# A change to a kernel

A Trainium2 kernel in Tile for eight cores. Each change is traced through the code before it is run; then its result is given, and at the end why.

## The inputs

From the reference program:

~~~python
D_MODEL = 2048
BATCH = 1
SEQ = 256
DEPTH = 1
ATTN_WIDTH = D_MODEL // 2
HEAD_DIM = 64
N_DIFF_HEADS = ATTN_WIDTH // (2 * HEAD_DIM)
SSM_WIDTH = D_MODEL // 2
SSM_GROUP = 16
N_SSM_GROUPS = SSM_WIDTH // SSM_GROUP
SSM_STATE = 64
D_FF = -(-8 * D_MODEL // (3 * 256)) * 256
IN_COLS = 3 * ATTN_WIDTH + SSM_WIDTH + 2 * D_MODEL
Q_BLOCK = 128
EPS = 1e-6
DT_MIN = 1e-3
DT_MAX = 1e-1
NEG_INF = -1e30
kernel_name = "hybrid_diffattn_s5_gated_block"
_first_inputs = setup_float32
_narrow_inputs = setup_float32
~~~

The reference program's inputs, by name, type and shape, before any split over the cores:

~~~text
x: bfloat16 [1, 256, 2048]
w_in: bfloat16 [1, 2048, 8192]
lambda_q1: bfloat16 [1, 64]
lambda_k1: bfloat16 [1, 64]
lambda_q2: bfloat16 [1, 64]
lambda_k2: bfloat16 [1, 64]
subln_w: bfloat16 [1, 128]
ssm_a_re: bfloat16 [1, 64, 64]
ssm_a_im: bfloat16 [1, 64, 64]
ssm_log_dt: bfloat16 [1, 64]
ssm_b_re: bfloat16 [1, 64, 64, 16]
ssm_b_im: bfloat16 [1, 64, 64, 16]
ssm_c_re: bfloat16 [1, 64, 16, 64]
ssm_c_im: bfloat16 [1, 64, 16, 64]
ssm_d: bfloat16 [1, 64, 16]
w_glu: bfloat16 [1, 1024, 1024]
b_glu: bfloat16 [1, 1024]
w_attn_branch: bfloat16 [1, 1024, 2048]
w_ssm_branch: bfloat16 [1, 1024, 2048]
w_out: bfloat16 [1, 2048, 2048]
norm_mix_pre: bfloat16 [1, 2048]
norm_mix_post: bfloat16 [1, 2048]
w_ffn_gate: bfloat16 [1, 2048, 5632]
w_ffn_up: bfloat16 [1, 2048, 5632]
w_ffn_down: bfloat16 [1, 5632, 2048]
norm_ffn_pre: bfloat16 [1, 2048]
norm_ffn_post: bfloat16 [1, 2048]
~~~

## The kernel

This version passes the check below. Parts that the changes do not touch are left out, as marked.

~~~python
import math
from concourse import mybir
import concourse.bass as bass
BF = mybir.dt.bfloat16
F32 = mybir.dt.float32
I32 = mybir.dt.int32
ALU = mybir.AluOpType
ACT = mybir.ActivationFunctionType
AX = mybir.AxisListType
CORES = ("core_a", "core_b", "hbm")
D = 2048
EPS = 1e-6
LAM_INIT = 0.8 - 0.6 * math.exp(-0.3 * 0)
TWO_PI = 6.2831845
MAGIC = 12582912.0
GROUPS = [list(range(8))]
def input_shard_spec():
    last = (None, None, CORES)
    return {
        "w_glu": last,
        "w_attn_branch": last,
        "w_ssm_branch": last,
        "w_out": last,
        "w_ffn_gate": last,
        "w_ffn_up": last,
        "w_ffn_down": (None, CORES, None),
        "b_glu": (None, CORES),
        "norm_mix_post": (None, CORES),
        "norm_ffn_post": (None, CORES),
        "ssm_a_re": (None, CORES, None),
        "ssm_a_im": (None, CORES, None),
        "ssm_log_dt": (None, CORES),
        "ssm_b_re": (None, CORES, None, None),
        "ssm_b_im": (None, CORES, None, None),
        "ssm_c_re": (None, CORES, None, None),
        "ssm_c_im": (None, CORES, None, None),
        "ssm_d": (None, CORES, None),
    }
def kernel(tc, ins, outs):
    nc = tc.nc
    V, S, G, T = nc.vector, nc.scalar, nc.gpsimd, nc.tensor
    sync_dep = mybir.DependencyInfo(mybir.DependencyClass.Sync, mybir.DependencyReason.DATA)
    E_ = mybir.EngineType
    with tc.sbuf_pool(name="sb", bufs=1) as sb, tc.psum_pool(name="ps", bufs=1) as ps, \
# ... lines 45 to 47 left out
        def sbt(shape, dt, name, **kw):
            return cur[0].tile(shape, dt, name=name, **kw)
        def mm():
            return ps.tile([128, 512], F32, name="mm", bufs=6)
        def trp(shape, dt):
            return ps.tile(shape, dt, name="tr", bufs=2)
        x_tok = sbt([128, 2, D], BF, "x_tok")
        ev_s = sbt([128, 8, 2], F32, "ev_s")
        ev_ya = sbt([128, 8, 256], BF, "ev_ya")
        ev_yst = sbt([128, 1048], F32, "ev_yst")
        ev_ys = ev_yst[:, 0:1024].bitcast(BF).rearrange("p (r t) -> p r t", r=8)
        ev_ygt = sbt([128, 1032], F32, "ev_ygt")
        ev_yg = ev_ygt[:, 0:1024].bitcast(BF).rearrange("p (r t) -> p r t", r=8)
        ev_mt = sbt([128, 2064], F32, "ev_mt")
        xuT = sbt([128, 16, 256], BF, "xuT")
        ev_ht = sbt([128, 2064], F32, "ev_ht")
        ev_h = ev_ht[:].rearrange("p (r f) -> p r f", r=8)
        ev_f = [ev_ya[:], ev_yg]
        ev_m = [ev_mt[:, 1024 * a:1024 * a + 1024].bitcast(BF).rearrange("p (r f) -> p r f", r=8) for a in range(2)]
        ev_o = [t[:, 0:1032].rearrange("p (r f) -> p r f", r=8) for t in (ev_yst, ev_ygt)]
        ev_w = [ev_mt[:, 1032 * a:1032 * a + 1032].rearrange("p (r f) -> p r f", r=8) for a in range(2)]
        shared = [ev_s, ev_ya, ev_yst, ev_ygt, ev_mt, ev_ht]
        vec_n = sbt([17, 128], BF, "vec_n")
        vec_s = sbt([12, 128], BF, "vec_s")
        vec_l = sbt([22, 128], BF, "vec_l")
        prep_cm = tc.sbuf_pool(name="prep", bufs=1)
        prep = prep_cm.__enter__()
        def pt(shape, dt, name, **kw):
            return prep.tile(shape, dt, name=name, **kw)
        xo_sb = sbt([128, 2, 256], BF, "xo_sb")
        b_sb = pt([128, 2, 4, 16], BF, "b_sb")
        c_nat = pt([128, 2, 64], BF, "c_nat")
        q, sm = nc.scalar, nc.sync
        xv = ins["x"][0].rearrange("(a p) c -> p a c", p=128)
        def xload(n):
            sm.dma_start(out=x_tok[:, :, 512 * n:512 * n + 512], in_=xv[:, :, 512 * n:512 * n + 512])
        xload(0)
        q.dma_start(out=vec_s[8:12, :].rearrange("i (g p) -> i g p", g=2),
                    in_=ins["ssm_log_dt"][0].rearrange("(i g o) -> i g o", g=2, o=1).to_broadcast([4, 2, 64]))
        sm.dma_start(out=vec_s[0:4, :], in_=ins["ssm_a_re"][0].rearrange("(i g) p -> i (g p)", i=4))
        sm.dma_start(out=vec_s[4:8, :], in_=ins["ssm_a_im"][0].rearrange("(i g) p -> i (g p)", i=4))
# ... lines 89 to 95 left out
        sm.dma_start(out=xo_sb[:], in_=xv[:, :, bass.ds(pid * 256, 256)])
# ... lines 97 to 101 left out
        def wload(out, in_, win=6):
            d = nc.sync.dma_start(out=out, in_=in_)
            if len(wq) >= win:
                tc.add_manual_dep(d.ins, wq[-win].ins.name, sync_dep, reason="window")
            wq.append(d)
            return d
        def gload(out, in_, after, win=3):
            d = wload(out, in_, win)
            tc.add_manual_dep(d.ins, after.ins.name, sync_dep, reason="gate")
            return d
        w_in = sbt([128, 16 * 1024], BF, "w_in", tag="big")
        win = ins["w_in"][0].rearrange("(k p) c -> p k c", p=128)
        def wpart(k0, n):
            return w_in[:, 16 * k0:16 * (k0 + n)].rearrange("p (k c) -> p k c", c=n)
        w_s, w_q, w_k, w_v = (wpart(128 * i, 128) for i in range(4))
        w_ga, w_gs = wpart(512, 256), wpart(768, 256)
        def inload(t, base, n, after=None, **kw):
            for k in range(0, 16, 8):
                src = win[:, k:k + 8, bass.ds(pid * n + base, n)]
                if after is not None:
                    gload(t[:, k:k + 8, :], src, after, **kw)
                else:
                    wload(t[:, k:k + 8, :], src, **kw)
        inload(w_s, 3072, 128)
        ident = sbt([128, 128], BF, "ident")
        ident_f = sbt([128, 128], F32, "ident_f")
        G.memset(ident_f[:], 0.0)
        G.affine_select(out=ident_f[:], in_=ident_f[:], compare_op=ALU.not_equal, fill=1.0, base=0, pattern=[[-1, 128]], channel_multiplier=1)
        G.dma_start(out=vec_n[0:16, :], in_=ins["norm_mix_pre"][0].rearrange("(k p) -> k p", p=128))
        for ri, nm in enumerate(("ssm_c_re", "ssm_c_im")):
            G.dma_start(out=c_nat[:, ri, :], in_=ins[nm][0].rearrange("g h p -> (g h) p"))
        with tc.collective(replica_groups=GROUPS, shared_outs=[t[:] for t in shared], sems=13) as cc:
            ones_f = sbt([1, 128], F32, "ones_f")
            cmask = sbt([128, 128], BF, "cmask")
            zrow = sbt([128, 512], BF, "zrow")
            kk = sbt([128, 41], F32, "kk")
            G.iota(kk[:, 0:9], pattern=[[1, 9]], base=0, channel_multiplier=0, allow_small_or_imprecise_dtypes=True)
            G.iota(kk[:, 9:41], pattern=[[8, 32]], base=0, channel_multiplier=0, allow_small_or_imprecise_dtypes=True)
            mhalf = sbt([128, 4], F32, "mhalf")
            G.memset(mhalf[:], -0.5)
# ... lines 142 to 145 left out
            hpi = sbt([128, 1], F32, "hpi")
            V.memset(hpi[:], math.pi / 2)
            V.memset(zrow[:], 0.0)
            V.memset(ones_f[:], 1.0)
# ... lines 150 to 156 left out
            V.memset(Pexp[:], 0.0)
            def rsq(o, i):
                G.tensor_tensor(o, i, mhalf[:, 0:o.shape[1]], ALU.pow)
            def cols(vec, n, name):
                p = trp([128, 64], BF)
                T.transpose(p[:, 0:n], vec[:], ident[0:n, 0:n])
                o = sbt([128, n], F32, name)
                V.tensor_copy(o[:], p[:, 0:n])
                return o
            sem = list(cc.sems)
            def gather(dst, src, s, pat="R p f -> S p R f"):
                cc.remote_dma_broadcast_einops(dst, src, remote_sem=s, repeat=pat)
                cc.wait_inc(s, 16, acquire=[dst])
            sq = sbt([128, 2], F32, "sq")
            jx = pt([128, 256], BF, "jx")
            def xtr(n):
                p = ps.tile([128, 4, 256], BF, name="mm", bufs=6)
                for j in range(4):
                    for a in range(2):
                        T.transpose(p[:, j, 128 * a:128 * a + 128], x_tok[:, a, 512 * n + 128 * j:512 * n + 128 * j + 128], ident[:])
                return p
            def xev(p, *ks):
                for k in ks:
                    V.tensor_scalar(xuT[:, k], p[:, k % 4], npre[:, k:k + 1], None, ALU.mult)
            def xev_a(p, *ks):
                for k in ks:
                    S.activation(xuT[:, k], p[:, k % 4], ACT.Copy, scale=npre[:, k:k + 1])
# ... lines 184 to 259 left out
            def warmup(n):
                for i in range(n):
                    T.matmul(wps[:], zrow[:, 0:128], zrow[:], start=True, stop=True)
# ... lines 263 to 291 left out
            V.tensor_add(fp[:, 1], fA[:, 1], fB[:, 0])
            def cmul(eng, o, coef, k0, rr, val, vr):
                eng.tensor_tensor(o[:], coef[:, rr, k0:k0 + 8, :].unsqueeze(3).to_broadcast([128, 8, 4, 16]),
                                  val[:, vr].unsqueeze(1).to_broadcast([128, 8, 4, 16]), ALU.mult)
            def c4(nm):
                return prep.tile([128, 8, 4, 16], F32, name=nm, bufs=2)
# ... lines 298 to 313 left out
            for g in range(2):
                G.tensor_tensor(Qexp[hs_[g], 0, 1:9, :, g, :], QA0[hs_[g]], QB0[hs_[g]], ALU.subtract)
            def proj(w, c0, n=128):
                p = mm()
                for k in range(16):
                    T.matmul(p[0:n, 0:256], w[:, k, c0:c0 + n], xuT[:, k, :], start=(k == 0), stop=(k == 15))
                return p
            def rowbc(col, p):
                T.matmul(p, col.to_broadcast([128, 128]), ident_f[:], start=True, stop=True)
            Pt = pt([128, 2, 8, 128], BF, "Pt")
            def pexp_t(r):
                pp = ps.tile([128, 8, 128], BF, name="mm", bufs=6)
                for k in range(8):
                    T.transpose(pp[:, k, :], Pexp[:, r, k].rearrange("p i g h -> p (i g h)"), ident[:])
                return pp
# ... lines 329 to 379 left out
            def vproj(a):
                pvv = mm()
                for k in range(16):
                    T.matmul(pvv[:, 0:128], xuT[:, k, 128 * a:128 * a + 128], w_v[:, k, :], start=(k == 0), stop=(k == 15))
                S.activation(v_sb[:, a], pvv[:, 0:128], ACT.Copy, scale=r0[:, a:a + 1])
# ... lines 385 to 389 left out
            def both(t):
                return rot[:, t].unsqueeze(1).to_broadcast([128, 2, 4, 32])
# ... lines 392 to 402 left out
            V.tensor_mul(kT[:], pk[:, 0:256], r0b[:])
            yp = mm()
            ypv = yp[:, 0:256].rearrange("p (c t) -> p c t", t=8)
            uv = u[:].rearrange("p (c t) -> p c t", t=8)
            for k in range(8):
                T.matmul(ypv[:, :, k:8], Kexp[:, k, :], uv[:, :, 0:8 - k], start=(k == 0), stop=True, skip_group_check=True)
            for t in range(8):
                for i in range(4):
                    for r in range(2):
                        T.matmul(ypv[32 * i:32 * i + 32, 1:32, t], Qexp[:, r, t + 1, i].rearrange("p g h -> p (g h)"),
                                 st[:, r, i, 0:31], start=False, stop=True, tile_position=(0, 32 * i), skip_group_check=True)
            ys2 = sbt([128, 256], BF, "ys2")
            gq = sbt([128, 256], F32, "gq")
            prep_cm.__exit__(None, None, None)
            late_cm = tc.sbuf_pool(name="late", bufs=1, reuse_waits="tile")
            sb = late_cm.__enter__()
            cur[0] = sb
            wfp_row = sbt([128, 256], BF, "wfp_row")
            w_ab = sbt([128, 8, 256], BF, "w_ab")
            w_sb = sbt([128, 8, 256], BF, "w_sb")
            w_o = sbt([128, 16, 256], BF, "w_o")
            yh = sbt([128, 256], F32, "yh")
            def scores(a):
                nk = 128 * (a + 1)
                sps = []
                for c in range(2):
                    sp = mm()
                    sl = slice(64 * c, 64 * c + 64)
                    T.matmul(sp[:, 0:nk], qT[sl, 128 * a:128 * a + 128], kT[sl, 0:nk], start=True, stop=True)
                    T.matmul(sp[:, 128 * a:nk], ident[:], cmask[:], start=False, stop=True, skip_group_check=True)
                    sps.append(sp)
                return sps
            def rmax(a, sps):
                nk = 128 * (a + 1)
                mx = sb.tile([128, 2], F32, name="mx", bufs=2)
                for c in range(2):
                    V.tensor_reduce(out=mx[:, c:c + 1], in_=sps[c][:, 0:nk], axis=AX.X, op=ALU.max, negate=True)
                return mx
            def sexp(a, sps, mx):
                nk = 128 * (a + 1)
                sm_ = sb.tile([128, 2], F32, name="sm", bufs=2)
                pe = []
                for c in range(2):
                    e = sb.tile([128, 256], F32, name="pexp", bufs=4)
                    S.activation(e[:, 0:nk], sps[c][:, 0:nk], ACT.Exp, bias=mx[:, c:c + 1], accum_out=sm_[:, c:c + 1])
                    pe.append(e)
                return pe, sm_
            def combine(a, pe, sm_):
                nk = 128 * (a + 1)
                rr = sb.tile([128, 2], F32, name="rr", bufs=2)
                V.reciprocal(rr[:], sm_[:])
                V.tensor_scalar(pe[1][:, 0:nk], pe[1][:, 0:nk], rr[:, 1:2], nlb[:], ALU.mult, ALU.mult)
                am = sb.tile([128, 256], BF, name="am", bufs=2)
                V.scalar_tensor_tensor(am[:, 0:nk], pe[0][:, 0:nk], rr[:, 0:1], pe[1][:, 0:nk], ALU.mult, ALU.add)
                return am
            def amt(a, am):
                aT = sb.tile([128, 2, 128], BF, name="aT", bufs=2)
                tp = trp([128, 2, 128], BF)
                for b in range(a + 1):
                    T.transpose(tp[:, b], am[:, 128 * b:128 * b + 128], ident[:])
                V.tensor_copy(aT[:, 0:a + 1], tp[:, 0:a + 1])
                return aT
            def pv(a, aT, ss):
                op = mm()
                for b in range(a + 1):
                    T.matmul(op[:, 0:128], aT[:, b], v_sb[:, b], start=(b == 0), stop=(b == a))
                jk = sb.tile([128, 256], F32, name="jk", bufs=1)
                S.activation(jk[:, 0:128], op[:, 0:128], ACT.Square, accum_out=ss[:, a:a + 1])
                return op
            def ynorm(op, ss):
                yn = sb.tile([128, 128], BF, name="yn", bufs=2)
                V.tensor_scalar(yn[:], op[:, 0:128], ss, None, ALU.mult)
                return yn
            yT = sbt([128, 256], BF, "yT")
            def yfin(a, yn):
                tp = trp([128, 128], BF)
                T.transpose(tp[:], yn[:], ident[:])
                return V.tensor_scalar(yT[:, 128 * a:128 * a + 128], tp[:], sub2[:], None, ALU.mult)
            zin = sb.tile([128, 16, 256], BF, name="zin")
            ones_b = sb.tile([128, 1], BF, name="ones_b")
            V.memset(ones_b[:], 1.0)
            def xn(n, eng=None):
                p = xtr(n)
                for j in range(4):
                    k = 4 * n + j
                    if eng is None:
                        S.activation(zin[:, k], p[:, j], ACT.Copy, scale=npf[:, k:k + 1])
                    else:
                        eng.tensor_scalar(zin[:, k], p[:, j], npf[:, k:k + 1], None, ALU.mult)
            sga = sbt([128, 2, 256], F32, "sga")
            sgs = sbt([128, 2, 256], F32, "sgs")
            def gate_mm(w, j, a):
                p = mm()
                ts = slice(128 * a, 128 * a + 128)
                for k in range(16):
                    T.matmul(p[:, 0:128], w[:, k, 128 * j:128 * j + 128], xuT[:, k, ts], start=(k == 0), stop=(k == 15))
                return p
            def gate_ev(s_t, j, a, p):
                ts = slice(128 * a, 128 * a + 128)
                V.tensor_mul(s_t[:, j, ts], p[:, 0:128], r0b[:, ts])
                S.activation(s_t[:, j, ts], s_t[:, j, ts], ACT.Tanh, scale=0.5)
# ... lines 504 to 506 left out
            GC, GS = 0.044715, math.sqrt(2.0 / math.pi)
            S.activation(gq[:], yp[:, 0:256], ACT.Square)
            V.scalar_tensor_tensor(gq[:], gq[:], 1.0 / GC, yp[:, 0:256], ALU.add, ALU.mult)
            lp = sb.tile([1, 2, 64], F32, name="lp")
            V.tensor_mul(lp[:], lamv[:, 0:4:2, :], lamv[:, 1:4:2, :])
            S.activation(gq[:], gq[:], ACT.Tanh, scale=GC * GS)
            ls = sb.tile([1, 2], F32, name="ls")
# ... lines 514 to 519 left out
            le = sb.tile([1, 2], F32, name="le")
            S.activation(le[:], ls[:], ACT.Exp)
            e1m = rmax(1, s1)
            nlam = sb.tile([1, 1], F32, name="nlam")
# ... lines 524 to 534 left out
            hbg = sb.tile([128, 1], F32, name="hbg")
            V.tensor_scalar(hbg[:], bglu, 0.5, None, ALU.mult)
            sub2 = sb.tile([128, 1], F32, name="sub2")
# ... lines 538 to 549 left out
            ss = sb.tile([128, 2], F32, name="ss")
# ... lines 551 to 554 left out
            gather(ev_yg, yg[:], sem[2])
            gload(w_ab[:], ins["w_attn_branch"][0].rearrange("(k p) c -> p k c", p=128), yg_i)
            V.tensor_scalar(ss[:], ss[:], 1.0 / 128, EPS, ALU.mult, ALU.add)
            rsq(ss[:], ss[:])
            gA = gate_mm(w_ga, 0, 0)
            xn(0)
            yn0 = ynorm(o0, ss[:, 0:1])
            yn1 = ynorm(o1, ss[:, 1:2])
            yfin(0, yn0)
            ya_i = yfin(1, yn1)
            gather(ev_ya[:], yT[:], sem[3])
            gate_ev(sga, 0, 0, gA)
            gate_ev(sga, 1, 0, gate_mm(w_ga, 1, 0))
            wov = ins["w_out"][0].rearrange("(k p) c -> p k c", p=128)
            gload(w_o[:, 0:8], wov[:, 0:8], ya_i)
            wload(w_o[:, 8:16], wov[:, 8:16], win=3)
            sm.dma_start(out=wfp_row[:], in_=ins["norm_ffn_post"][0:1, :].to_broadcast([128, 256]))
            for j in range(2):
                gate_ev(sgs, j, 0, gate_mm(w_gs, j, 0))
            xn(1)
            w_gu = sbt([128, 16, 1472], BF, "w_gu")
            wgv = ins["w_ffn_gate"][0].rearrange("(k p) c -> p k c", p=128)
            wuv = ins["w_ffn_up"][0].rearrange("(k p) c -> p k c", p=128)
            def guhalf(k, half, after=None):
                o = w_gu[:, k:k + 2, 768 * half:768 * half + 704]
                if after is None:
                    wload(o, (wgv, wuv)[half][:, k:k + 2], win=4)
                else:
                    gload(o, (wgv, wuv)[half][:, k:k + 2], after, win=4)
            def guload(k, after=None):
                guhalf(k, 0, after)
                guhalf(k, 1, after)
            m_own = sbt([128, 2, 2, 128], BF, "m_own")
            def branch(a, w, ev, gt_):
                ts = slice(128 * a, 128 * a + 128)
                p = mm()
                for j in range(2):
                    for k in range(8):
                        T.matmul(p[:, 128 * j:128 * j + 128], w[:, k, 128 * j:128 * j + 128], ev[:, k, ts], start=(k == 0), stop=(k == 7))
                V.scalar_tensor_tensor(gt_[:, :, ts], gt_[:, :, ts], 1.0, p[:, 0:256].rearrange("p (j t) -> p j t", j=2), ALU.add, ALU.mult)
            def merge(a):
                ts = slice(128 * a, 128 * a + 128)
                i_ = V.tensor_add(m_own[:, a], sgs[:, :, ts], sga[:, :, ts])
                gather(ev_m[a], m_own[:, a].rearrange("p j t -> p (j t)"), sem[4 + a])
                return i_
            branch(0, w_sb, ev_yg, sgs)
            branch(0, w_ab, ev_ya, sga)
            guload(0, merge(0))
            guhalf(2, 0)
            for j in range(2):
                gate_ev(sga, j, 1, gate_mm(w_ga, j, 1))
            xn(2)
            o_w = sbt([128, 2, 256], BF, "o_w")
            o_msg = sbt([128, 2, 129], F32, "o_msg")
            r1 = sb.tile([128, 2], F32, name="r1")
            r2 = sb.tile([128, 2], F32, name="r2")
            def u5(k):
                G.tensor_copy(w_gu[:, k:k + 2, 704:768], w_gu[:, k:k + 2, 1408:1472])
            def wout(a):
                msg = o_msg[:, a, 0:128].bitcast(BF)
                owT = sb.tile([128, 2, 128], BF, name="owT", bufs=2)
                osq = sb.tile([128, 2, 128], BF, name="osq", bufs=2)
                for j in range(2):
                    p = trp([128, 128], F32)[:] if a else mm()[:, 0:128]
                    for k in range(16):
                        T.matmul(p, w_o[:, k, 128 * j:128 * j + 128], ev_m[a][:, k // 2, (k % 2) * 128:(k % 2) * 128 + 128], start=(k == 0), stop=(k == 15))
                    S.activation(osq[:, j], p, ACT.Square, scale=1.0 / math.sqrt(D))
                    V.tensor_scalar(msg[:, 128 * j:128 * j + 128], p, wpn[:, j:j + 1], None, ALU.mult)
                    S.activation(owT[:, j], p, ACT.Copy, scale=wpo[:, j:j + 1])
                st_ = trp([128, 1], F32)
                for j in range(2):
                    T.matmul(st_[:], osq[:, j], ones_b[:], start=(j == 0), stop=(j == 1))
                i_ = V.tensor_copy(o_msg[:, a, 128:129], st_[:])
                gather(ev_o[a], o_msg[:, a], sem[6 + a])
                return owT, i_
            def otok(a, owT):
                tp = trp([128, 256], BF)
                for j in range(2):
                    T.transpose(tp[:, 128 * j:128 * j + 128], owT[:, j], ident[:])
                return V.tensor_copy(o_w[:, a], tp[:])
            def zstats(a):
                V.tensor_reduce(out=r1[:, a:a + 1], in_=ev_o[a][:, :, 128:129].rearrange("p r s -> p s r"), axis=AX.X, op=ALU.add)
                V.tensor_scalar(r1[:, a:a + 1], r1[:, a:a + 1], EPS, None, ALU.add)
                rsq(r1[:, a:a + 1], r1[:, a:a + 1])
            def zrow_(a):
                p = trp([128, 128], F32)
                rowbc(r1[:, a:a + 1], p[:])
                rb = sb.tile([128, 128], BF, name="rb", bufs=2)
                V.tensor_copy(rb[:], p[:])
                return rb
            def zfill(a, rb, *parts):
                ts = slice(128 * a, 128 * a + 128)
                evo = ev_o[a][:, :, 0:128].bitcast(BF)
                for k0, n in parts:
                    tz = sb.tile([128, 4, 128], BF, name="tz", bufs=2)
                    V.tensor_tensor(tz[:, 0:n].rearrange("p (r j) t -> p r j t", j=2), evo[:, k0 // 2:(k0 + n) // 2].rearrange("p r (j t) -> p r j t", j=2),
                                    rb[:].unsqueeze(1).unsqueeze(1).to_broadcast([128, n // 2, 2, 128]), ALU.mult)
                    V.tensor_tensor(zin[:, k0:k0 + n, ts], zin[:, k0:k0 + n, ts], tz[:, 0:n], ALU.add)
            r2b = sb.tile([128, 256], F32, name="r2b")
            h_msg = sb.tile([128, 258], F32, name="h_msg")
            def hown(a):
                hf = sb.tile([128, 256], F32, name="jk", bufs=1)
                V.scalar_tensor_tensor(hf[:], o_w[:, a], r1[:, a:a + 1], xo_sb[:, a], ALU.mult, ALU.add)
                G.tensor_copy(h_msg[:, 128 * a:128 * a + 128].bitcast(BF), hf[:])
                S.activation(hf[:], hf[:], ACT.Square, scale=1.0 / math.sqrt(D), accum_out=h_msg[:, 256 + a:257 + a])
            hid = sb.tile([128, 6, 256], BF, name="hid")
            acc = []
            def gu(j, k, t0=0, t1=256):
                rhs = zin[:, k, t0:t1]
                if j < 5:
                    for h in range(2):
                        c0 = 768 * h + 128 * j
                        T.matmul(acc[j][:, 256 * h + t0:256 * h + t1], w_gu[:, k, c0:c0 + 128], rhs, start=(k == 0 and h == 0 and t0 == 0), stop=True, skip_group_check=True)
                else:
                    T.matmul(acc[5][:, t0:t1], w_gu[:, k, 640:768], rhs, start=(k == 0 and t0 == 0), stop=True, skip_group_check=True)
            def gus(k0, k1, t0=0, t1=256):
                for k in range(k0, k1):
                    for j in range(6):
                        gu(j, k, t0, t1)
            owT0, i_ = wout(0)
            guhalf(2, 1, i_)
            guload(4)
            xn(3, V)
            gate_ev(sgs, 0, 1, gate_mm(w_gs, 0, 1))
            gate_ev(sgs, 1, 1, gate_mm(w_gs, 1, 1))
            u5(0)
            zstats(0)
            branch(1, w_sb, ev_yg, sgs)
            rb0 = zrow_(0)
            zfill(0, rb0, (0, 2))
            branch(1, w_ab, ev_ya, sga)
            guload(6, merge(1))
            guload(8)
            u5(2)
            zfill(0, rb0, (2, 2), (4, 4), (8, 4), (12, 4))
            otok(0, owT0)
            hown(0)
            acc += [mm() for _ in range(6)]
            K1, KA, KS = 4, 10, 12
            gus(0, K1, 0, 128)
            owT1, i_ = wout(1)
            guload(10, i_)
            for k in range(12, 16, 2):
                guload(k)
            u5(4)
            u5(6)
            u5(8)
            gus(K1, 8, 0, 128)
            otok(1, owT1)
            gus(8, KA, 0, 128)
            zstats(1)
            rb1 = zrow_(1)
            zfill(1, rb1, (0, 2), (2, 2), (4, 4), (8, 4), (12, 4))
            hown(1)
            gather(ev_h, h_msg[:], sem[8])
            for k in range(10, 16, 2):
                u5(k)
            gus(0, KA, 128, 256)
            w_d_t = sbase.tile([128, 16 * 1024], BF, name="w_d", tag="big")
            w_d = w_d_t[:, 0:6 * D].rearrange("p (j c) -> p j c", c=D)
            wdv = ins["w_ffn_down"][0]
            for j in range(5):
                wload(w_d[:, j, :], wdv[j * 128:(j + 1) * 128, :], win=3)
            wload(w_d[0:64, 5, :], wdv[640:704, :], win=3)
            S.activation(warm[:], zero1[:], ACT.Silu)
            gus(KA, KS)
            V.tensor_reduce(out=r2[:], in_=ev_h[:, :, 256:258].rearrange("p r s -> p s r"), axis=AX.X, op=ALU.add)
            V.tensor_scalar(r2[:], r2[:], EPS, None, ALU.add)
            rsq(r2[:], r2[:])
            for a in range(2):
                p = trp([128, 128], F32)
                rowbc(r2[:, a:a + 1], p[:])
                S.copy(r2b[:, 128 * a:128 * a + 128], p[:])
            pend = []
            def hmul(n, j, pu_, uu):
                V.tensor_mul(hid[0:n, j], pu_, uu[0:n])
            for j in range(6):
                for k in range(KS, 16):
                    gu(j, k)
                if j < 5:
                    sg_, su, n = slice(0, 128), slice(0, 128), 128
                    pg_, pu_ = acc[j][:, 0:256], acc[j][:, 256:512]
                else:
                    sg_, su, n = slice(0, 64), slice(64, 128), 64
                    pg_, pu_ = acc[5][0:64, 0:256], acc[5][64:128, 0:256]
                gg = sb.tile([128, 256], F32, name="gg", bufs=2)
                uu = sb.tile([128, 256], F32, name="uu", bufs=2)
                tt = sb.tile([128, 256], F32, name="tt", bufs=2)
                V.tensor_mul(gg[0:n], pg_, r2b[sg_])
                S.activation(tt[0:n], gg[0:n], ACT.Silu)
                G.tensor_mul(uu[0:n], tt[0:n], r2b[0:n])
                pend.append((n, j, pu_, uu))
                if j:
                    hmul(*pend.pop(0))
            hmul(*pend.pop(0))
            ot = outs[0][0].rearrange("(a p) c -> a p c", p=128)
            def down(a, mid=None):
                fpart = sb.tile([128, 4, 512], BF, name="fpart", bufs=2)
                for n in range(4):
                    if mid is not None and n == 2:
                        mid()
                    p = mm()
                    for j in range(6):
                        kk_ = 128 if j < 5 else 64
                        T.matmul(p[:], hid[0:kk_, j, 128 * a:128 * a + 128], w_d[0:kk_, j, 512 * n:512 * n + 512], start=(j == 0), stop=(j == 5))
                    if n % 2:
                        V.tensor_copy(fpart[:, n], p[:])
                    else:
                        S.copy(fpart[:, n], p[:])
                cc.remote_dma_broadcast_einops(ev_f[a], fpart[:].rearrange("p n (s f) -> p (n s) f", s=2), remote_sem=sem[9 + a],
                                               rearrange="R p S f -> S p R f")
                cc.wait_inc(sem[9 + a], 16, acquire=[ev_f[a]])
            def reduce(a):
                p = mm()
                for r in range(8):
                    T.matmul(p[:, 0:256], ident[:], ev_f[a][:, r, :], start=(r == 0), stop=(r == 7))
                wm = sb.tile([128, 129], F32, name="wm", bufs=2)
                fo = sb.tile([128, 256], BF, name="fo", bufs=2)
                S.activation(fo[:], p[:, 0:256], ACT.Square, accum_out=wm[:, 128:129])
                V.tensor_mul(wm[:, 0:128].bitcast(BF), p[:, 0:256], wfp_row[:])
                gather(ev_w[a], wm[:], sem[11 + a])
            def fin(a):
                r3 = sb.tile([128, 1], F32, name="r3", bufs=2)
                V.tensor_reduce(out=r3[:], in_=ev_w[a][:, :, 128:129].rearrange("p r o -> p (r o)"), axis=AX.X, op=ALU.add)
                V.tensor_scalar(r3[:], r3[:], 1.0 / D, EPS, ALU.mult, ALU.add)
                rsq(r3[:], r3[:])
                evw = ev_w[a][:, :, 0:128].bitcast(BF)
                for n in range(2):
                    oo = sb.tile([128, 4, 256], BF, name="oo", bufs=2)
                    V.scalar_tensor_tensor(oo[:], evw[:, 4 * n:4 * n + 4, :], r3[:], ev_h[:, 4 * n:4 * n + 4, 128 * a:128 * a + 128].bitcast(BF), ALU.mult, ALU.add)
                    nc.sync.dma_start(out=ot[a][:, 1024 * n:1024 * n + 1024], in_=oo[:].rearrange("p r c -> p (r c)"))
            down(0)
            down(1, lambda: reduce(0))
            fin(0)
            reduce(1)
            fin(1)
            late_cm.__exit__(None, None, None)
~~~

## The check

Each version is built for the chip and then run in the instruction-level simulator with its race detector on. The run must end, and the outputs must be finite and agree with the reference within bounds. A version can fail by a data race, a semaphore race, a deadlock, NaN or inf, wrong values, a read of memory that it has not written, or a refusal by the build. The simulator fills memory that was never written with NaN and refuses most reads of bytes that still belong to an earlier tile. Tile gives a tile its slot at its first write; tiles of one tag take their slots in the order in which the code first writes them, while other ready work may be reordered; a deadlock over slots is found when the kernel is built. The race detector takes semaphore waits and drains, with what follows from them, as order. Queue order serves between TensorE's matmuls and transposes, except in the row-tile case below; on another engine it does not order a compute instruction's write after an earlier compute instruction's read, whatever the distance. It also counts as data races, when nothing orders them, two engines on one PSUM bank and 32-partition quadrant, reads included; two matmuls from different row tiles of one tiling mode into one bank and quadrant; and two Pool instructions in which different Q7 cores both read or both write the same 16 partitions, the cores being counted from each operand's start partition. A wait on an engine's compute instruction covers its earlier compute instructions. Most reads of SBUF or PSUM bytes last written under another tensor's name are refused, padding included.

## Change 1, to the kernel above

~~~diff
--- before.py
+++ after.py
@@ -26,7 +26,6 @@
         "w_ffn_down": (None, CORES, None),
         "b_glu": (None, CORES),
         "norm_mix_post": (None, CORES),
-        "norm_ffn_post": (None, CORES),
         "ssm_a_re": (None, CORES, None),
         "ssm_a_im": (None, CORES, None),
         "ssm_log_dt": (None, CORES),
@@ -60,13 +59,14 @@
         ev_yg = ev_ygt[:, 0:1024].bitcast(BF).rearrange("p (r t) -> p r t", r=8)
         ev_mt = sbt([128, 2064], F32, "ev_mt")
         xuT = sbt([128, 16, 256], BF, "xuT")
-        ev_ht = sbt([128, 2064], F32, "ev_ht")
-        ev_h = ev_ht[:].rearrange("p (r f) -> p r f", r=8)
-        ev_f = [ev_ya[:], ev_yg]
+        ev_ht = sbt([128, 256], F32, "ev_ht")
+        ev_h = ev_ht[:].bitcast(BF).rearrange("p (a f) -> p a f", a=2)
+        ev_f1 = ev_yst[:, 0:1024].bitcast(BF)
         ev_m = [ev_mt[:, 1024 * a:1024 * a + 1024].bitcast(BF).rearrange("p (r f) -> p r f", r=8) for a in range(2)]
         ev_o = [t[:, 0:1032].rearrange("p (r f) -> p r f", r=8) for t in (ev_yst, ev_ygt)]
-        ev_w = [ev_mt[:, 1032 * a:1032 * a + 1032].rearrange("p (r f) -> p r f", r=8) for a in range(2)]
-        shared = [ev_s, ev_ya, ev_yst, ev_ygt, ev_mt, ev_ht]
+        ev_out = [ev_mt[:, 1024 * a:1024 * a + 1024].bitcast(BF).rearrange("p (r f) -> p r f", r=8) for a in range(2)]
+        ev_r = sbt([128, 8, 2], F32, "ev_r")
+        shared = [ev_r, ev_s, ev_ya, ev_yst, ev_ygt, ev_mt, ev_ht]
         vec_n = sbt([17, 128], BF, "vec_n")
         vec_s = sbt([12, 128], BF, "vec_s")
         vec_l = sbt([22, 128], BF, "vec_l")
@@ -130,7 +130,7 @@
         G.dma_start(out=vec_n[0:16, :], in_=ins["norm_mix_pre"][0].rearrange("(k p) -> k p", p=128))
         for ri, nm in enumerate(("ssm_c_re", "ssm_c_im")):
             G.dma_start(out=c_nat[:, ri, :], in_=ins[nm][0].rearrange("g h p -> (g h) p"))
-        with tc.collective(replica_groups=GROUPS, shared_outs=[t[:] for t in shared], sems=13) as cc:
+        with tc.collective(replica_groups=GROUPS, shared_outs=[t[:] for t in shared], sems=16) as cc:
             ones_f = sbt([1, 128], F32, "ones_f")
             cmask = sbt([128, 128], BF, "cmask")
             zrow = sbt([128, 512], BF, "zrow")
@@ -417,7 +417,8 @@
             late_cm = tc.sbuf_pool(name="late", bufs=1, reuse_waits="tile")
             sb = late_cm.__enter__()
             cur[0] = sb
-            wfp_row = sbt([128, 256], BF, "wfp_row")
+            wf8 = sbt([8, 256], BF, "wf8")
+            wfp = sbt([128, 256], BF, "wfp")
             w_ab = sbt([128, 8, 256], BF, "w_ab")
             w_sb = sbt([128, 8, 256], BF, "w_sb")
             w_o = sbt([128, 16, 256], BF, "w_o")
@@ -481,8 +482,9 @@
             zin = sb.tile([128, 16, 256], BF, name="zin")
             ones_b = sb.tile([128, 1], BF, name="ones_b")
             V.memset(ones_b[:], 1.0)
-            def xn(n, eng=None):
-                p = xtr(n)
+            def xn(n):
+                xnev(n, xtr(n))
+            def xnev(n, p, eng=None):
                 for j in range(4):
                     k = 4 * n + j
                     if eng is None:
@@ -568,7 +570,7 @@
             wov = ins["w_out"][0].rearrange("(k p) c -> p k c", p=128)
             gload(w_o[:, 0:8], wov[:, 0:8], ya_i)
             wload(w_o[:, 8:16], wov[:, 8:16], win=3)
-            sm.dma_start(out=wfp_row[:], in_=ins["norm_ffn_post"][0:1, :].to_broadcast([128, 256]))
+            sm.dma_start(out=wf8[:], in_=ins["norm_ffn_post"][0].rearrange("(b f) -> b f", b=8))
             for j in range(2):
                 gate_ev(sgs, j, 0, gate_mm(w_gs, j, 0))
             xn(1)
@@ -604,6 +606,18 @@
             for j in range(2):
                 gate_ev(sga, j, 1, gate_mm(w_ga, j, 1))
             xn(2)
+            sel = sbt([128, 8, 128], BF, "sel")
+            e16 = sbt([128, 16], F32, "e16")
+            e8 = sbt([128, 16], F32, "e8")
+            bsum = sbt([128, 128], F32, "bsum")
+            rep8 = sbt([8, 128], BF, "rep8")
+            G.memset(sel[:], 0.0)
+            V.tensor_copy(rep8[:].rearrange("p (t b) -> p t b", b=8), ident[0:8, 0:8].unsqueeze(1).to_broadcast([8, 16, 8]))
+            V.tensor_reduce(out=e16[:], in_=ident_f[:].rearrange("p (r t) -> p t r", r=8), axis=AX.X, op=ALU.add)
+            V.tensor_reduce(out=e8[:], in_=ident_f[:].rearrange("p (t b) -> p t b", b=8), axis=AX.X, op=ALU.add)
+            V.tensor_scalar(bsum[:].rearrange("p (t b) -> p t b", b=8), e8[:].unsqueeze(2).to_broadcast([128, 16, 8]), 1.0 / D, None, ALU.mult)
+            for b in range(8):
+                V.tensor_copy(sel[:, b].rearrange("p (t c) -> p t c", c=8)[:, :, b:b + 1], e16[:].unsqueeze(2))
             o_w = sbt([128, 2, 256], BF, "o_w")
             o_msg = sbt([128, 2, 129], F32, "o_msg")
             r1 = sb.tile([128, 2], F32, name="r1")
@@ -621,12 +635,14 @@
                     S.activation(osq[:, j], p, ACT.Square, scale=1.0 / math.sqrt(D))
                     V.tensor_scalar(msg[:, 128 * j:128 * j + 128], p, wpn[:, j:j + 1], None, ALU.mult)
                     S.activation(owT[:, j], p, ACT.Copy, scale=wpo[:, j:j + 1])
+                return owT, osq
+            def ostat(a, osq):
                 st_ = trp([128, 1], F32)
                 for j in range(2):
                     T.matmul(st_[:], osq[:, j], ones_b[:], start=(j == 0), stop=(j == 1))
-                i_ = V.tensor_copy(o_msg[:, a, 128:129], st_[:])
+                i_ = V.tensor_scalar(o_msg[:, a, 128:129], st_[:], EPS / 8, None, ALU.add)
                 gather(ev_o[a], o_msg[:, a], sem[6 + a])
-                return owT, i_
+                return i_
             def otok(a, owT):
                 tp = trp([128, 256], BF)
                 for j in range(2):
@@ -634,7 +650,6 @@
                 return V.tensor_copy(o_w[:, a], tp[:])
             def zstats(a):
                 V.tensor_reduce(out=r1[:, a:a + 1], in_=ev_o[a][:, :, 128:129].rearrange("p r s -> p s r"), axis=AX.X, op=ALU.add)
-                V.tensor_scalar(r1[:, a:a + 1], r1[:, a:a + 1], EPS, None, ALU.add)
                 rsq(r1[:, a:a + 1], r1[:, a:a + 1])
             def zrow_(a):
                 p = trp([128, 128], F32)
@@ -651,14 +666,16 @@
                                     rb[:].unsqueeze(1).unsqueeze(1).to_broadcast([128, n // 2, 2, 128]), ALU.mult)
                     V.tensor_tensor(zin[:, k0:k0 + n, ts], zin[:, k0:k0 + n, ts], tz[:, 0:n], ALU.add)
             r2b = sb.tile([128, 256], F32, name="r2b")
-            h_msg = sb.tile([128, 258], F32, name="h_msg")
+            h_msg = sb.tile([128, 256], F32, name="h_msg")
+            h_st = sb.tile([128, 2], F32, name="h_st")
             def hown(a):
                 hf = sb.tile([128, 256], F32, name="jk", bufs=1)
                 V.scalar_tensor_tensor(hf[:], o_w[:, a], r1[:, a:a + 1], xo_sb[:, a], ALU.mult, ALU.add)
                 G.tensor_copy(h_msg[:, 128 * a:128 * a + 128].bitcast(BF), hf[:])
-                S.activation(hf[:], hf[:], ACT.Square, scale=1.0 / math.sqrt(D), accum_out=h_msg[:, 256 + a:257 + a])
+                S.activation(hf[:], hf[:], ACT.Square, scale=1.0 / math.sqrt(D), accum_out=h_st[:, a:a + 1])
             hid = sb.tile([128, 6, 256], BF, name="hid")
             acc = []
+            V.memset(hid[64:128, 5], 0.0)
             def gu(j, k, t0=0, t1=256):
                 rhs = zin[:, k, t0:t1]
                 if j < 5:
@@ -671,14 +688,15 @@
                 for k in range(k0, k1):
                     for j in range(6):
                         gu(j, k, t0, t1)
-            owT0, i_ = wout(0)
-            guhalf(2, 1, i_)
+            owT0, osq0 = wout(0)
+            x3_ = xtr(3)
+            guhalf(2, 1, ostat(0, osq0))
             guload(4)
-            xn(3, V)
+            xnev(3, x3_, V)
             gate_ev(sgs, 0, 1, gate_mm(w_gs, 0, 1))
-            gate_ev(sgs, 1, 1, gate_mm(w_gs, 1, 1))
             u5(0)
             zstats(0)
+            gate_ev(sgs, 1, 1, gate_mm(w_gs, 1, 1))
             branch(1, w_sb, ev_yg, sgs)
             rb0 = zrow_(0)
             zfill(0, rb0, (0, 2))
@@ -687,105 +705,132 @@
             guload(8)
             u5(2)
             zfill(0, rb0, (2, 2), (4, 4), (8, 4), (12, 4))
-            otok(0, owT0)
-            hown(0)
             acc += [mm() for _ in range(6)]
-            K1, KA, KS = 4, 10, 12
+            K1, KA = 4, 10
             gus(0, K1, 0, 128)
-            owT1, i_ = wout(1)
-            guload(10, i_)
+            u5(4)
+            owT1, osq1 = wout(1)
+            gus(K1, K1 + 1, 0, 128)
+            guload(10, ostat(1, osq1))
             for k in range(12, 16, 2):
                 guload(k)
-            u5(4)
+            otok(0, owT0)
+            p = trp([128, 256], F32)
+            T.matmul(p[:], rep8[:], wf8[:], start=True, stop=True)
+            S.copy(wfp[:], p[:])
+            hown(0)
             u5(6)
             u5(8)
-            gus(K1, 8, 0, 128)
-            otok(1, owT1)
-            gus(8, KA, 0, 128)
+            gus(K1 + 1, 8, 0, 128)
             zstats(1)
             rb1 = zrow_(1)
-            zfill(1, rb1, (0, 2), (2, 2), (4, 4), (8, 4), (12, 4))
+            gus(8, KA, 0, 128)
+            zfill(1, rb1, (0, 2), (2, 2), (4, 4))
+            otok(1, owT1)
             hown(1)
-            gather(ev_h, h_msg[:], sem[8])
-            for k in range(10, 16, 2):
-                u5(k)
-            gus(0, KA, 128, 256)
+            gather(ev_r[:], h_st[:], sem[14])
             w_d_t = sbase.tile([128, 16 * 1024], BF, name="w_d", tag="big")
             w_d = w_d_t[:, 0:6 * D].rearrange("p (j c) -> p j c", c=D)
             wdv = ins["w_ffn_down"][0]
             for j in range(5):
                 wload(w_d[:, j, :], wdv[j * 128:(j + 1) * 128, :], win=3)
+            V.memset(w_d[64:128, 5, :], 0.0)
             wload(w_d[0:64, 5, :], wdv[640:704, :], win=3)
+            cc.remote_dma_broadcast_einops(ev_ht[:], h_msg[:], remote_sem=sem[8], rearrange="R (S p) f -> S (p R) f")
+            cc.wait_inc(sem[8], 16, acquire=[ev_ht[:]])
+            zfill(1, rb1, (8, 4), (12, 4))
+            for k in range(10, 16, 2):
+                u5(k)
+            gus(0, KA, 128, 256)
             S.activation(warm[:], zero1[:], ACT.Silu)
-            gus(KA, KS)
-            V.tensor_reduce(out=r2[:], in_=ev_h[:, :, 256:258].rearrange("p r s -> p s r"), axis=AX.X, op=ALU.add)
+            V.tensor_reduce(out=r2[:], in_=ev_r[:].rearrange("p r s -> p s r"), axis=AX.X, op=ALU.add)
             V.tensor_scalar(r2[:], r2[:], EPS, None, ALU.add)
             rsq(r2[:], r2[:])
-            for a in range(2):
+            fpart = [sb.tile([128, 4, 512], BF, name="fpart", bufs=2) for _ in range(2)]
+            def r2row(a):
                 p = trp([128, 128], F32)
                 rowbc(r2[:, a:a + 1], p[:])
                 S.copy(r2b[:, 128 * a:128 * a + 128], p[:])
-            pend = []
-            def hmul(n, j, pu_, uu):
-                V.tensor_mul(hid[0:n, j], pu_, uu[0:n])
-            for j in range(6):
-                for k in range(KS, 16):
-                    gu(j, k)
-                if j < 5:
-                    sg_, su, n = slice(0, 128), slice(0, 128), 128
-                    pg_, pu_ = acc[j][:, 0:256], acc[j][:, 256:512]
-                else:
-                    sg_, su, n = slice(0, 64), slice(64, 128), 64
-                    pg_, pu_ = acc[5][0:64, 0:256], acc[5][64:128, 0:256]
-                gg = sb.tile([128, 256], F32, name="gg", bufs=2)
-                uu = sb.tile([128, 256], F32, name="uu", bufs=2)
-                tt = sb.tile([128, 256], F32, name="tt", bufs=2)
-                V.tensor_mul(gg[0:n], pg_, r2b[sg_])
-                S.activation(tt[0:n], gg[0:n], ACT.Silu)
-                G.tensor_mul(uu[0:n], tt[0:n], r2b[0:n])
-                pend.append((n, j, pu_, uu))
-                if j:
-                    hmul(*pend.pop(0))
-            hmul(*pend.pop(0))
-            ot = outs[0][0].rearrange("(a p) c -> a p c", p=128)
-            def down(a, mid=None):
-                fpart = sb.tile([128, 4, 512], BF, name="fpart", bufs=2)
-                for n in range(4):
-                    if mid is not None and n == 2:
-                        mid()
-                    p = mm()
-                    for j in range(6):
-                        kk_ = 128 if j < 5 else 64
-                        T.matmul(p[:], hid[0:kk_, j, 128 * a:128 * a + 128], w_d[0:kk_, j, 512 * n:512 * n + 512], start=(j == 0), stop=(j == 5))
-                    if n % 2:
-                        V.tensor_copy(fpart[:, n], p[:])
+            def hid_half(a, j0=0, j1=6):
+                ts = slice(128 * a, 128 * a + 128)
+                tu = slice(256 + 128 * a, 384 + 128 * a)
+                pend = []
+                def hmul(n, j, pu_, uu):
+                    V.tensor_mul(hid[0:n, j, ts], pu_, uu[0:n])
+                for j in range(j0, j1):
+                    for k in range(KA, 16):
+                        gu(j, k, 128 * a, 128 * a + 128)
+                    if j < 5:
+                        n, pg_, pu_ = 128, acc[j][:, ts], acc[j][:, tu]
                     else:
-                        S.copy(fpart[:, n], p[:])
-                cc.remote_dma_broadcast_einops(ev_f[a], fpart[:].rearrange("p n (s f) -> p (n s) f", s=2), remote_sem=sem[9 + a],
-                                               rearrange="R p S f -> S p R f")
-                cc.wait_inc(sem[9 + a], 16, acquire=[ev_f[a]])
-            def reduce(a):
-                p = mm()
-                for r in range(8):
-                    T.matmul(p[:, 0:256], ident[:], ev_f[a][:, r, :], start=(r == 0), stop=(r == 7))
-                wm = sb.tile([128, 129], F32, name="wm", bufs=2)
+                        n, pg_, pu_ = 64, acc[5][0:64, ts], acc[5][64:128, ts]
+                    gg = sb.tile([128, 128], F32, name="gg", bufs=2)
+                    uu = sb.tile([128, 128], F32, name="uu", bufs=2)
+                    tt = sb.tile([128, 128], F32, name="tt", bufs=2)
+                    V.tensor_mul(gg[0:n], pg_, r2b[0:n, ts])
+                    S.activation(tt[0:n], gg[0:n], ACT.Silu)
+                    G.tensor_mul(uu[0:n], tt[0:n], r2b[0:n, ts])
+                    pend.append((n, j, pu_, uu))
+                    if j > j0:
+                        hmul(*pend.pop(0))
+                hmul(*pend.pop(0))
+            def down(a, p, c0, c1, j0=0, j1=6):
+                for j in range(j0, j1):
+                    T.matmul(p[:, 0:c1 - c0], hid[:, j, 128 * a:128 * a + 128], w_d[:, j, c0:c1], start=(j == 0), stop=(j == 5))
+            r2row(0)
+            r2row(1)
+            hid_half(0)
+            hid_half(1, 0, 3)
+            for n in range(4):
+                p = mm() if n > 1 else trp([128, 512], F32)
+                down(0, p, 512 * n, 512 * n + 512)
+                (V.tensor_copy if n % 2 else S.copy)(fpart[0][:, n], p[:])
+            cc.remote_dma_broadcast_einops(ev_ya[:], fpart[0][:].rearrange("p n (s f) -> p (n s) f", s=2), remote_sem=sem[9],
+                                           rearrange="R (S t) b f -> S (t b) R f")
+            cc.wait_inc(sem[9], 16, acquire=[ev_ya[:]])
+            fp1 = fpart[1][:].rearrange("p n f -> p (n f)")
+            def send(c0, c1, s_):
+                cc.remote_dma_broadcast_einops(ev_f1[:, c0:c1], fp1[:, c0:c1], remote_sem=s_, rearrange="R (S t) f -> S (R t) f")
+                cc.wait_inc(s_, 16, acquire=[ev_f1[:, c0:c1]])
+            def last(a, f, *cuts):
+                s1 = sb.tile([128, 1], F32, name="s1", bufs=2)
                 fo = sb.tile([128, 256], BF, name="fo", bufs=2)
-                S.activation(fo[:], p[:, 0:256], ACT.Square, accum_out=wm[:, 128:129])
-                V.tensor_mul(wm[:, 0:128].bitcast(BF), p[:, 0:256], wfp_row[:])
-                gather(ev_w[a], wm[:], sem[11 + a])
-            def fin(a):
+                fw = sb.tile([128, 256], F32, name="fw", bufs=2)
+                om = sb.tile([128, 256], BF, name="om", bufs=2)
                 r3 = sb.tile([128, 1], F32, name="r3", bufs=2)
-                V.tensor_reduce(out=r3[:], in_=ev_w[a][:, :, 128:129].rearrange("p r o -> p (r o)"), axis=AX.X, op=ALU.add)
-                V.tensor_scalar(r3[:], r3[:], 1.0 / D, EPS, ALU.mult, ALU.add)
+                S.activation(fo[:], f, ACT.Square, accum_out=s1[:])
+                V.tensor_mul(fw[:], f, wfp[:])
+                p = trp([128, 1], F32)
+                T.matmul(p[:], bsum[:], s1[:], start=True, stop=True)
+                V.tensor_scalar(r3[:], p[:], EPS, None, ALU.add)
                 rsq(r3[:], r3[:])
-                evw = ev_w[a][:, :, 0:128].bitcast(BF)
-                for n in range(2):
-                    oo = sb.tile([128, 4, 256], BF, name="oo", bufs=2)
-                    V.scalar_tensor_tensor(oo[:], evw[:, 4 * n:4 * n + 4, :], r3[:], ev_h[:, 4 * n:4 * n + 4, 128 * a:128 * a + 128].bitcast(BF), ALU.mult, ALU.add)
-                    nc.sync.dma_start(out=ot[a][:, 1024 * n:1024 * n + 1024], in_=oo[:].rearrange("p r c -> p (r c)"))
-            down(0)
-            down(1, lambda: reduce(0))
-            fin(0)
-            reduce(1)
-            fin(1)
+                V.scalar_tensor_tensor(om[:], fw[:], r3[:], ev_h[:, a], ALU.mult, ALU.add)
+                ov = outs[0][0, 128 * a:128 * a + 128].rearrange("(r t) (b f) -> (t b) r f", r=8, b=8)
+                for (p0, p1), s_ in cuts:
+                    gather(ev_out[a][p0:p1], om[p0:p1], s_)
+                for (p0, p1), s_ in cuts:
+                    nc.sync.dma_start(out=ov[p0:p1], in_=ev_out[a][p0:p1])
+            hid_half(1, 3, 6)
+            pn = [mm() for _ in range(4)]
+            for n in range(2):
+                down(1, pn[n], 512 * n, 512 * n + 512, 0, 5)
+            for n in range(2):
+                down(1, pn[n], 512 * n, 512 * n + 512, 5, 6)
+                S.copy(fpart[1][:, n], pn[n][:])
+            f0 = sb.tile([128, 256], F32, name="f0")
+            V.tensor_reduce(out=f0[:], in_=ev_ya[:].rearrange("p r f -> p f r"), axis=AX.X, op=ALU.add)
+            down(1, pn[2], 1024, 1536)
+            last(0, f0[:], ((0, 128), sem[12]))
+            S.copy(fpart[1][:, 2], pn[2][:])
+            send(0, 1536, sem[10])
+            down(1, pn[3], 1536, 1792)
+            S.copy(fp1[:, 1536:1792], pn[3][:, 0:256])
+            p = trp([128, 256], F32)
+            down(1, p, 1792, 2048)
+            V.tensor_copy(fp1[:, 1792:2048], p[:])
+            send(1536, 2048, sem[11])
+            p = mm()
+            for b in range(8):
+                T.matmul(p[:, 0:256], sel[:, b], ev_f1[:, 256 * b:256 * b + 256], start=(b == 0), stop=(b == 7))
+            last(1, p[:, 0:256], ((0, 64), sem[13]), ((64, 128), sem[15]))
             late_cm.__exit__(None, None, None)
~~~

### Trace

1. Hunks in order.
- The shard spec drops `norm_ffn_post`.
- `ev_ht` shrinks to [128,256] F32. `ev_f1` aliases `ev_yst`, `ev_out` aliases `ev_mt`, and `ev_r` is new and shared.
- `sems` goes from 13 to 16.
- `wf8` [8,256] and `wfp` replace `wfp_row`.
- `xn` splits into `xtr` and `xnev`.
- Constants `sel`, `e16`, `e8`, `bsum` and `rep8` are added.
- `ostat` splits from `wout`, and EPS moves into the statistic.
- `h_msg` is [128,256], `h_st` is new, and the pad rows of `hid` and `w_d` are zeroed.
- The FFN half of the schedule is reordered, tokens are split over ranks by partition, and the tail is `send`, `last` and `ev_out`.

2. Does `norm_ffn_post` have the shape its new read needs? Unsharded it is 2048 long, and `"(b f) -> b f", b=8` gives [8,256], which fits `wf8`. `rep8[k,(t b)]` copies `ident[0:8,0:8]` sixteen times, so `rep8.T @ wf8` puts weight block b on partition 8t+b. The product goes to a 1 KiB PSUM tile and ScalarE copies it to `wfp`. The layout agrees with step 4.

3. Are the selection constants right? `e16[p,t]` sums `ident_f[p,16r+t]` over r, so it is 1 where p%16 = t. `sel[:,b]` is zeroed by Pool and then gets `e16` at columns 8t+b. The two writes touch one tile, so Tile orders them. `e8[p,t]` is 1 where p//8 = t, and `bsum[k,m]` is 1/2048 where k//8 = m//8. The prep pool has closed, but `ident_f` is still read late by the unchanged `rowbc`, so it is live.

4. Do the new scatters meet their readers?
- `"R (S p) f -> S (p R) f"` sends tokens 16S..16S+15, so rank S gets token p, block R on partition 8p+R. `ev_h[:, a]` is the bitcast 256 columns of half a.
- For half 0, `"R (S t) b f -> S (t b) R f"` fills `ev_ya` partition 8t+b, slot R; summing over r gives `f0` with the same layout.
- For half 1, `ev_f1` has partition 16R+t and 2048 columns. The product of `sel[:,b]` with columns 256b..256b+255, over b = 0..7, gives partition 8t+b.
- `ov` is `(t b) r f`; t strides 2048 elements and b strides 256, so the 128 partitions merge with stride 256.
All three agree. The DMA page of the Trainium skill warns that only dim 0 may step partitions. On the destination, (t b) is one run of 128 partitions and (p R) one run of step 8, so each is a single leading dim. The lowering inside the library is not printed.

5. Semaphores: printed uses are 2..7, then 8, 9, 10, 11, 12, 13, 14, 15, each waited once at 16. Two sends share none, and index 15 fits 16. No wait can be met by another transfer's increments.

6. Can a remote write hit a buffer still being read?
- `ev_ya`: a peer sends `fpart[0]` only after its `wout(1)`, which needs this core's `merge(1)`, whose VectorE add follows `branch(1, w_ab, ev_ya, sga)`.
- `ev_yst` was `ev_o[0]`, read by `zstats(0)` and `zfill(0)`. The peer's `fpart[1]` needs `r2`, hence this core's `h_st`. That is written by ScalarE after the VectorE op in `hown(1)`, which is later than `zfill(0)` on that engine, and a wait on an engine's compute instruction covers its earlier compute instructions.
- `ev_out[0]` and `ev_out[1]` cover `ev_m[0]` and `ev_m[1]`, read by `wout`; peers get to `last` only after this core's `fpart`, which follows both.
Each write trails the readers through received data.

7. Slots of tag `mm` (6). `acc` takes all six. `down(0)` uses `trp` for n = 0, 1, and `mm` for n = 2, 3, after `hid_half(1, 0, 3)` has flushed its `pend`, so acc[0..2] are free. `pn` then takes four: from acc[2], the two of `down(0)` once they are copied out, and one from acc[3..5], freed by `hid_half(1, 3, 6)`. The final `p = mm()` can take one of the two left. With `x3_` first written after the two `wout(0)` tiles, no order is inverted.

8. Slots of tag `tr` (2): `ostat`, `zrow_`, two in `wout(1)`, `otok`, `wfp`, and so on are each evacuated by a following instruction that needs no later `tr` tile. The largest is [128,512] F32, one bank; 6 + 2 = 8 banks.

9. Accumulation in `acc[j]`: `start` is true only at k=0, h=0, t0=0, so the bank's bits clear once; half 1 starts with `start=False` on clear columns and overwrites. In `hid_half(0)`, k = 10..15 on columns 0:128 complete a sum begun by `gus` over 0..3, 4, 5..7, 8..9. Half 1 has 0..9 then 10..15. Does VectorE read bank j while PE writes its other half in `hid_half(1)`? Tile serialises same-bank pairs of two engines within a tensor.

10. Are reordered producers in time? `u5(0)` and `u5(2)` precede `gus(0,4)`; `u5(4)` precedes `gus(4,5)`; `u5(6)` and `u5(8)` precede `gus(5,8)` and `gus(8,10)`; `u5(10..14)` precede the k = 10..15 work. `zfill(1)` parts (8,4) and (12,4) precede `gus(0, KA, 128, 256)`. `zfill(0)` with (12,4) follows `xnev(3, x3_, V)`.

11. Unwritten bytes: `down` now reads all 128 rows of j=5. `hid[64:128, 5]` and `w_d[64:128, 5, :]` are memset, and rows 0:64 come from `hmul` and the load. `fpart[1]` is filled 0:1536 before the first `send`, then 1536:1792 and 1792:2048. `ev_r` and `ev_ht` are filled by gathers whose waits acquire them.

12. Statistics: EPS/8 from eight ranks sums to EPS, so `zstats` may drop its add. `r2` and `r3` still add it.

13. Operands: Pool sees only SBUF (`uu`, `tt`, `r2b`, `r3`). The j=5 product has one PSUM input at 64:128 and one SBUF input. In `last(1)` ScalarE and VectorE both read `p`, again serialised as one tensor. Space falls: `ev_ht` loses 7 KiB and the `gg`, `uu`, `tt` tiles halve.

14. No fault stands. The riskiest new access is the remote write into `ev_f1` over `ev_o[0]`, closed by `gather(ev_r[:], h_st[:], sem[14])` following `hown(1)`. What remains is the partition-splitting scatter in the unprinted library. The forecast is a pass.

Verdict before the run: it passes the check (chance of passing: 82 in 100).

### Result

The version passed the check.

## Why change 1 passed

A near version failed with a data race:

~~~text
concourse.bass_interp.WorkerRaceCondition: Worker process crashed during simulation: 1 (exit code 1), 2 (exit code 1), 3 (exit code 1), 4 (exit code 1), 5 (exit code 1), 6 (exit code 1), 7 (exit code 1), 8 (exit code 1)
Worker 1 raised bass_rust.RaceCondition: Multi-core race on ev_ygt_106: prior op issued by core 0, current op issued by core 1 (detected on core 0)
WRITE(ev_ygt_106) without proper synchronization with prior op READ(ev_ygt_106) which is core 0 DVE instruction #163, but this WRITE is only synchronized with core 0 DVE instructions through #161.
[cut]
~~~

From that version to this one (the hunks that bear on the fault; 4 others are left out):

~~~diff
--- before.py
+++ after.py
@@ -62,5 +62,5 @@
         ev_ht = sbt([128, 256], F32, "ev_ht")
         ev_h = ev_ht[:].bitcast(BF).rearrange("p (a f) -> p a f", a=2)
-        ev_f1 = ev_ygt[:, 0:1024].bitcast(BF)
+        ev_f1 = ev_yst[:, 0:1024].bitcast(BF)
         ev_m = [ev_mt[:, 1024 * a:1024 * a + 1024].bitcast(BF).rearrange("p (r f) -> p r f", r=8) for a in range(2)]
         ev_o = [t[:, 0:1032].rearrange("p (r f) -> p r f", r=8) for t in (ev_yst, ev_ygt)]
@@ -772,27 +772,26 @@
                     G.tensor_mul(uu[0:n], tt[0:n], r2b[0:n, ts])
                     pend.append((n, j, pu_, uu))
-                    if j:
+                    if j > j0:
                         hmul(*pend.pop(0))
                 hmul(*pend.pop(0))
-            def down(a, n, p, half=None):
-                for j in range(6):
-                    T.matmul(p[:], hid[:, j, 128 * a:128 * a + 128], w_d[:, j, 512 * n:512 * n + 512], start=(j == 0), stop=(j == 5))
+            def down(a, p, c0, c1, j0=0, j1=6):
+                for j in range(j0, j1):
+                    T.matmul(p[:, 0:c1 - c0], hid[:, j, 128 * a:128 * a + 128], w_d[:, j, c0:c1], start=(j == 0), stop=(j == 5))
             r2row(0)
             r2row(1)
             hid_half(0)
-            hid_half(1)
+            hid_half(1, 0, 3)
             for n in range(4):
                 p = mm() if n > 1 else trp([128, 512], F32)
-                down(0, n, p)
+                down(0, p, 512 * n, 512 * n + 512)
                 (V.tensor_copy if n % 2 else S.copy)(fpart[0][:, n], p[:])
             cc.remote_dma_broadcast_einops(ev_ya[:], fpart[0][:].rearrange("p n (s f) -> p (n s) f", s=2), remote_sem=sem[9],
                                            rearrange="R (S t) b f -> S (t b) R f")
             cc.wait_inc(sem[9], 16, acquire=[ev_ya[:]])
-            def send(n0, n1, s_):
-                cs_ = slice(512 * n0, 512 * n1)
-                cc.remote_dma_broadcast_einops(ev_f1[:, cs_], fpart[1][:].rearrange("p n f -> p (n f)")[:, cs_], remote_sem=s_,
-                                               rearrange="R (S t) f -> S (R t) f")
-                cc.wait_inc(s_, 16, acquire=[ev_f1[:, cs_]])
-            def last(a, f, mid=None):
+            fp1 = fpart[1][:].rearrange("p n f -> p (n f)")
+            def send(c0, c1, s_):
+                cc.remote_dma_broadcast_einops(ev_f1[:, c0:c1], fp1[:, c0:c1], remote_sem=s_, rearrange="R (S t) f -> S (R t) f")
+                cc.wait_inc(s_, 16, acquire=[ev_f1[:, c0:c1]])
+            def last(a, f, *cuts):
                 s1 = sb.tile([128, 1], F32, name="s1", bufs=2)
                 fo = sb.tile([128, 256], BF, name="fo", bufs=2)
~~~

The place most easily broken is the peers' push into `ev_f1`, which reuses a gather buffer that another core may still be reading. Here `ev_f1 = ev_yst[:, 0:1024].bitcast(BF)` overlies `ev_o[0]`, whose printed readers are `zstats(0)` and `zfill(0)`. They come before `hown(1)` on VectorE. A peer's `fpart[1]` needs `r2`, hence this core's `h_st`, which ScalarE writes after the VectorE op of `hown(1)`. By the check's rule, a wait on an engine's compute instruction covers its earlier compute instructions, so those reads are ordered before the push.

The near version had `ev_f1 = ev_ygt[:, 0:1024].bitcast(BF)`, which is `ev_o[1]`. `zfill(1, rb1, (8, 4), (12, 4))` reads it after `gather(ev_r[:], h_st[:], sem[14])`, so the received statistic does not cover that read. The message shows the gap: core 1's WRITE of `ev_ygt_106` is synchronized with core 0 DVE only through #161, while the READ is #163. It names neither source line; likely the read is that late `zfill` and the write a `send` of `fpart[1]`. A count on `sem[10]` or `sem[11]` tells the receiver that data landed; it does not hold the sender until the receiver's old reads end.

On a chip. No chip run of this version is shown, and a pass in the simulator leaves that open.

The trace in hindsight. The forecast was right. Step 6 decided it: it followed the peers' `fpart[1]` back through `r2` and `h_st` to `hown(1)`, later than `zfill(0)`. It did not say that the same chain leaves the later `zfill(1)` uncovered. Its VectorE order is the code's order, not a data dependence, so it rests on the schedule the build kept. It passes over reads of `ev_ys`, the older use of those bytes, which lie in lines left out. Steps 4 and 14 left the library's partition-splitting scatter open; the pass settles that for the simulator only.

To carry over. When a pushed receive buffer is laid over an earlier gather buffer, list the old buffer's last reads on the receiving core, and check that the sender's push depends, through its data or a wait, on something that waits for them or, where compute instructions read it, on a compute instruction which follows them on the reading engine; a place later in the code on another engine is not enough.
